# A change to a kernel

A Trainium2 kernel in raw Bass. Each change is traced through the code before it is run; then its result is given, and at the end why.

## The inputs

From the reference program:

~~~python
D_MODEL = 1024
BATCH = 1
SEQ = 256
DEPTH = 2
N_HEADS = 16
QK_NOPE_DIM = 64
QK_ROPE_DIM = 32
QK_DIM = QK_NOPE_DIM + QK_ROPE_DIM
V_HEAD_DIM = 64
Q_LORA_RANK = 384
KV_LORA_RANK = 256
ROPE_THETA = 10000.0
Q_BLOCK = 128
HYENA_WIDTH = 1024
HYENA_ORDER = 2
SHORT_CONV_WIDTH = 3
FILTER_EMB_DIM = 33
FILTER_HIDDEN = 64
DECAY_TARGET = 1e-2
FAST_DECAY_PCT = 0.3
SLOW_DECAY_PCT = 1.5
N_EXPERTS = 16
EC_CAPACITY_FACTOR = 2
EXPERT_FF = 1408
N_BRANCHES = 2
RMS_EPS = 1e-6
COL_Q = 0
COL_KV = COL_Q + Q_LORA_RANK
COL_KROPE = COL_KV + KV_LORA_RANK
COL_HYENA = COL_KROPE + QK_ROPE_DIM
COL_GATE = COL_HYENA + (HYENA_ORDER + 1) * HYENA_WIDTH
IN_COLS = COL_GATE + N_BRANCHES * D_MODEL
kernel_name = "hybrid_mla_hyena_ec_moe_encoder"
~~~

The reference program's inputs, by name, type and shape:

~~~text
x: float32 [1, 256, 1024]
norm1_w: float32 [2, 1024]
w_in: float32 [2, 1024, 5792]
q_a_norm_w: float32 [2, 384]
w_q_b: float32 [2, 384, 1536]
kv_a_norm_w: float32 [2, 256]
w_kv_b: float32 [2, 256, 2048]
q_norm_w: float32 [2, 96]
k_norm_w: float32 [2, 96]
short_conv_w: float32 [2, 3, 3072]
short_conv_b: float32 [2, 3072]
filt_w1: float32 [2, 33, 64]
filt_b1: float32 [2, 64]
filt_freq1: float32 [2, 64]
filt_w2: float32 [2, 64, 64]
filt_b2: float32 [2, 64]
filt_freq2: float32 [2, 64]
filt_w3: float32 [2, 64, 2048]
filt_skip: float32 [2, 2, 1024]
w_attn_branch: float32 [2, 1024, 1024]
w_hyena_branch: float32 [2, 1024, 1024]
w_out: float32 [2, 1024, 1024]
norm2_w: float32 [2, 1024]
router_w: float32 [2, 1024, 16]
expert_w_gate: float32 [2, 16, 1024, 1408]
expert_w_up: float32 [2, 16, 1024, 1408]
expert_w_down: float32 [2, 16, 1408, 1024]
~~~

## The kernel

This version passes the check below. Parts that the changes do not touch are left out, as marked.

~~~python
from contextlib import ExitStack
import concourse.bass as bass
from concourse import mybir
F32 = mybir.dt.float32
ALU = mybir.AluOpType
ACT = mybir.ActivationFunctionType
AX = mybir.AxisListType
ds = bass.ds
P = 128
D, S, DEPTH = 1024, 256, 2
SB, DB = S // P, D // P
NH, NOPE, ROPE, VD = 16, 64, 32, 64
QK = NOPE + ROPE
HALF = ROPE // 2
QR, KVR = 384, 256
LAT = QR + ROPE + KVR
QB, KVB = QR // P, KVR // P
E, FF = 16, 1408
CAP = 2 * S // E
GROUP = P // CAP
NG = E // GROUP
CT = P // CAP
FB = 3
FT = FB * P
NF_TILES = FF // P
TILES = [[FB * j + b for j in range(CT) if FB * j + b < NF_TILES] for b in range(FB)]
QW = [min(FT, FF - FT * j) for j in range(CT)]
ROWS_LAST = CAP * len(TILES[FB - 1])
NF = 384
HW = 512
QC = 256
# ... lines 32 to 37 stand in the diff
UNIT = DB * 512
SLOT_AT = (0, 4096, 9856, 13952, 18176)
RING = len(SLOT_AT)
ROWS_HOMES = 3
SLOT = DB * FF
M1AT = 8192
M2AT = M1AT + DB * LAT
IA = DB + 1
UP_TAIL = 5
A_COLS = IA * FF
GBU = 2 * SLOT - A_COLS
SPARE = 3584
REGION = 12 * 1024 + SPARE + DB * S + 3072
SCR = NF_TILES * D + A_COLS - REGION
UNIT_HOMES = ((4, 0, 1, 2, 3, 4, 0, 1, 2, 3, 4, 0, 1, 2, 5, 6, 7),
              (1, 0, 2, 1, 0, 2, 1, 0, 2, 5, 6, 1, 0, 2, 5, 6, 7))
UNIT_ORDER = ((2, 3, 4, 5, 6, 7, 8, 9, 10, 11, 12, 13, 14, 15, 16),
              (2, 3, 4, 5, 6, 7, 8, 11, 9, 10, 12, 13, 14, 15, 16))
def unit_loads(L, n):
    home = UNIT_HOMES[L][n]
    return UNIT_HOMES[0].count(home) * L + UNIT_HOMES[L][0:n + 1].count(home)
def uT_block(b):
    return b // 4 % 3 * DB + b // 12 * 4 + b % 4
SPEC_AT = 2 * SLOT - 8 * D
FILTER_AT = SLOT_AT[2]
SPARE_FROM = E - GROUP
FILTER_STEPS = ((0, 1), (2, 3), (4, 5), (None, 6))
C_ID = 0
C_COS = P
C_SIN = C_COS + SB * HALF
C_IOTA = C_SIN + SB * HALF
C_ONES = C_IOTA + P
C_EPS = C_ONES + 1
C_SUM = C_EPS + 1
C_F = C_SUM + E
C_IF = C_F + NF
C_FEAT = C_IF + 4 * P
C_TRI = C_FEAT + S
C_N = C_TRI + P
NK = NF // 4
KSC = QR + KVR
TWO_PI = 6.283185307179586
TWO_PI_PARTS = (6.28125, 0.0019350051879882812, 3.0199159795074593e-07)
ROUND = 12582912.0
PI_BELOW = 3.1415925
V_N1, V_QA, V_KVA = 0, DB, DB + QB
V_CW = V_KVA + KVB
V_CB = V_CW + 3 * 24
V_SKIP = V_CB + 24
V_FB1 = V_SKIP + 16
V_N = V_FB1 + 4
W_N2, W_RT = 0, DB
EP = 32
W_N = DB + DB * EP
def build(nc, x, vecs, fvecs, qkw_in, consts_in, decay_in, w_lat, w_q_b, units_in,
          filt12, filt3, filt3_next, w_ga, w_gbu, w_down, w_down_last, out):
    with ExitStack() as ctx:
        def sb(name, cols):
            return ctx.enter_context(nc.sbuf_tensor(name, [P, cols], F32))
# ... lines 97 to 103 stand in the diff
        xt = sb("x", SB * D)
        xnT_t = sb("xnT", DB * S)
        uT_t = region[:, REGION:REGION + 24 * S]
        late = sb("late", FT + 80)
        cst = sb("consts", C_N)
        vec = sb("vec", V_N)
        fvec = sb("fvec", W_N)
        qkw = sb("qkw", 2 * QK)
        small = sb("small", 344)
        ps_t = ctx.enter_context(nc.psum_tensor("ps", [P, 8, 512], F32))
        def bank(b, n=512, off=0, rows=P, row0=0):
            return ps_t[row0:row0 + rows, b, off:off + n]
        ident = cst[:, C_ID:C_ID + P]
        x3 = xt[:, :].rearrange("p (b d) -> p b d", b=SB)
        xnT = xnT_t[:, :].rearrange("p (i s) -> p i s", i=DB)
        xn2 = xnT_t[:, :].rearrange("p (b d) -> p b d", b=SB)
        uT = uT_t[:, :].rearrange("p (c s) -> p c s", s=S)
        aT = aT_t[:, :].rearrange("p (i s) -> p i s", s=S)
        xw = R[:, 0:DB * S].rearrange("p (i s) -> p i s", i=DB)
        q_t = R[:, 0:SB * NH * QK].rearrange("p (b c) -> p b c", b=SB)
        q4 = R[:, 0:SB * NH * QK].rearrange("p (b h c) -> p b h c", b=SB, h=NH)
        k0 = SB * NH * QK
        k4 = R[:, k0:2 * k0].rearrange("p (b h c) -> p b h c", b=SB, h=NH)
        v_t = R[:, 2 * k0:2 * k0 + SB * D].rearrange("p (b c) -> p b c", b=SB)
        w3 = (R[:, 8192:8192 + 2048], ring[:, FILTER_AT:FILTER_AT + 1024])
        w12 = (R[0:64, 10240:10432], qkw[0:64, :])
        h2T = (R[:, 10432:10432 + P], ring[:, FILTER_AT + 4096:FILTER_AT + 4096 + S])
        h1T = (R[0:64, 10688:10688 + S], xnT_t[0:64, 960:960 + S])
        rr = (R[0:64, 10944:10944 + 768], xnT_t[0:64, 192:960])
        habs = (R[:, 10688:11712], xnT_t[:, 1024:2048])
        spec = [t.rearrange("p (n b c) -> p n b c", n=2, b=4) for t in (R[:, 0:8192], ring[:, SPEC_AT:2 * SLOT])]
        z_t = R[:, 8192:10240].rearrange("p (h b c) -> p h b c", h=2, b=SB)
        ab = R[0:NK, 10240:12288].rearrange("p (k c) -> p k c", k=4)
        lat = W[:, 0:SB * LAT].rearrange("p (b c) -> p b c", b=SB)
        latT = W[:, SB * LAT:SB * LAT + 5 * S].rearrange("p (i s) -> p i s", s=S)
        p_t = W[:, 0:1024].rearrange("p (t b k) -> p t b k", t=2, b=SB)
        pT_t = W[:, 1024:2048].rearrange("p (t b k) -> p t b k", t=2, b=SB)
        qkT = W[:, 2048:3072].rearrange("p (t c) -> p t c", t=2)
        decay = [t.rearrange("p (b c) -> p b c", b=SB) for t in
                 (region[:, 12 * 1024:12 * 1024 + 2048], ring[:, FILTER_AT + 2048:FILTER_AT + 4096])]
        hflt = ([W[:, i * 1024:(i + 1) * 1024].rearrange("p (b c) -> p b c", b=SB) for i in range(2)],
                [spec[1][:, 1, 0:SB, HW:D], xnT_t[:, 0:1024].rearrange("p (b c) -> p b c", b=SB)])
        terms = W[0:NK, 0:2048].rearrange("p (k c) -> p k c", k=4)
        yf = region[0:NK, 12 * 1024:12 * 1024 + 2048].rearrange("p (k c) -> p k c", k=4)
        gm_t = W[:, 1024:2048].rearrange("p (t c) -> p t c", t=2)
        qsq = uT_t[:, 3072:6144].rearrange("p (b h c) -> p b h c", b=SB, h=NH)
        ksq = aT_t[:, :].rearrange("p (b h c) -> p b h c", b=SB, h=NH)
        rpA = uT_t[:, 3072:3584].rearrange("p (h t c) -> p h t c", h=NH, t=2)
        rpB = uT_t[:, 3584:4096].rearrange("p (h t c) -> p h t c", h=NH, t=2)
# ... lines 153 to 163 stand in the diff
        picked = o_sb[:, 2 * S:2 * S + SB * E]
        top8 = late[0:E, FT:FT + 8]
        aff = late[:, FT + 16:FT + 16 + SB * E].rearrange("p (b e) -> p b e", b=SB)
        pos = late[:, FT + 48:FT + 48 + SB * E].rearrange("p (b e) -> p b e", b=SB)
        ones = cst[:, C_ONES:C_ONES + 1]
        n1 = small[:, 0:4]
        lr = small[:, 4:12]
        r2 = small[:, 340:344]
        ssqk = small[:, 12:76]
        rqk = small[:, 76:140]
        kr = small[:, 140:204].rearrange("p (b t c) -> p b t c", b=SB, t=2)
        krA = small[:, 204:268].rearrange("p (b t c) -> p b t c", b=SB, t=2)
        kss = small[:, 268:270]
        nmax = small[:, 270:274]
        rsum = small[:, 274:278]
        n2 = small[:, 278:282]
        lmax = small[:, 282:286]
        kt = small[:, 286:288]
        n2b = small[:, 336:338]
        hsum, hinv, hskip = small[:, 288:304], small[:, 304:320], small[:, 320:336]
        krB = uT_t[:, 2600:2664].rearrange("p (b t c) -> p b t c", b=SB, t=2)
        qsq_rows = uT_t[:, 3072:6144].rearrange("p (r c) -> p r c", c=QK)
        ksq_rows = aT_t[:, :].rearrange("p (r c) -> p r c", c=NOPE)
        pos_flat = late[:, FT + 48:FT + 48 + SB * E]
        sg = [ring[:, M1AT + i * 512:M1AT + (i + 1) * 512] for i in range(3)]
        sg += [region[:, 12 * 1024 + 2048 + i * 512:12 * 1024 + 2560 + i * 512] for i in range(3)]
        sg += [W[:, 2048 + i * 512:2560 + i * 512] for i in range(2)]
        m1 = ring[:, M1AT:M2AT].rearrange("p (i c) -> p i c", i=DB)
        m2 = [t.rearrange("p (i c) -> p i c", i=QB) for t in
              (ring[:, M2AT:M2AT + QB * NH * QK], region[:, 8192:8192 + QB * NH * QK])]
        def unit(L, n):
            home = UNIT_HOMES[L][n]
            if home >= RING:
                return R[:, (home - RING) * UNIT:(home - RING + 1) * UNIT]
            return ring[:, SLOT_AT[home]:SLOT_AT[home] + UNIT]
        def unit8(L, n):
            return unit(L, n).rearrange("p (i c) -> p i c", i=DB)
        def second_home(L, e):
            return e % 2 == 1 or (L < DEPTH - 1 and e == E - 2)
        wg_a = (ring[:, GBU:2 * SLOT], region[:, NF_TILES * D:NF_TILES * D + A_COLS])
        wg = [[a[:, i * FF:(i + 1) * FF] for i in range(DB)] for a in wg_a]
        wgbu = ring[:, 0:GBU]
        wu = [[a[:, DB * FF:A_COLS]] + [ring[:, i * FF:(i + 1) * FF] for i in range(DB - 1)] for a in wg_a]
        wd = R[:, 0:NF_TILES * D].rearrange("p (r d) -> p r d", r=NF_TILES)
        wd_last = R[:, 0:NF_TILES * D].rearrange("p (c r d) -> p c r d", c=D // QC, r=NF_TILES)
        names = """one_dve half_dve consts_in dft_in vec_in fvec_in qkw_in filt_in decay_in wqb_in filt3_in wgbu_in wga_third_in wga_last_in wu_tail_in out_done
        norm1_rms r_dve r2_dve xT_psum xw_dve xw_act r_psum xnT_dve lat_psum lat_rms lat_ready latT_psum latT_dve latT_act
        filt_psum arg_dve sin_act q_psum q_act kv_psum kv_dve ksq_act qkss_dve qkrms_act qw_pool kw_pool rqk_dve qkr_pool qkw_scaled qk_ready
        proj_psum conv_act conv_dve
        qkT_psum qkT_act score_psum max_dve exp_act p_dve pT_psum pT_dve pv_psum oT_act
        f3_psum h_dve habs_act habs_pool dft_psum hsum_psum hodd_act spec_dve
# ... lines 215 to 221 stand in the diff
        x_in = [sem(f"x_in{t}") for t in range(SB)]
        wlat_in = [sem(f"wlat_in{k}") for k in range(2)]
        wd_in = [sem(f"wd_in{b}") for b in range(5)]
        wga_in = [sem(f"wga_in{i}") for i in range(2)]
        unit_in = [sem(f"unit_in{i}") for i in range(RING + ROWS_HOMES)]
        block = ctx.enter_context(nc.Block())
        @block.sync
        def _(sp):
            for L in range(DEPTH):
                def unit_is_used(n):
                    if n == 0:
                        sp.wait_ge(s["kv_psum"], (L + 1) * 8)
                    elif n < 7:
                        sp.wait_ge(s["proj_psum"], L * 24 + 4 * n)
                    elif n < 11:
                        sp.wait_ge(s["gate_psum"], L * 8 + (4 if n < 9 else 8))
                    elif n < 15:
                        sp.wait_ge(s["branch_psum"], L * 8 + (4 if n < 13 else 8))
                    else:
                        sp.wait_ge(s["wout_psum"], L * 4 + (3 if n == 15 else 4))
                if L == 0:
                    for t in range(SB):
                        sp.dma_start(x3[:, t], x[0, t * P:(t + 1) * P]).then_inc(x_in[t], 16)
                else:
                    sp.wait_ge(s["h_dve"], (L + 1) * 4)
                sp.wait_ge(s["up_done"], L * E + FREE)
                for k in range(2):
                    cols = slice(DB * LAT // 2 * k, DB * LAT // 2 * (k + 1))
                    sp.dma_start(ring[:, M1AT + cols.start:M1AT + cols.stop], w_lat[L, :, cols]).then_inc(wlat_in[k], 16)
                def load_unit(n):
                    sp.dma_start(unit(L, n), units_in[L, n]).then_inc(unit_in[UNIT_HOMES[L][n]], 16)
                def load_q_up():
                    sp.dma_start(m2[L], w_q_b[L].rearrange("(i p) c -> p i c", p=P)).then_inc(s["wqb_in"], 16)
                load_unit(1)
                if L == 0:
                    load_q_up()
                load_unit(0)
                sp.dma_start(qkw[:, :], qkw_in[ds(L, 1), :].to_broadcast([P, 2 * QK])).then_inc(s["qkw_in"], 16)
                if L == 0:
                    sp.dma_start(cst[:, C_F:C_N], consts_in[:, C_F:C_N]).then_inc(s["dft_in"], 16)
                sp.wait_ge(s["xs_dve"], L * NG * 4 + FREE)
                sp.dma_start(fvec[:, :], fvecs[L]).then_inc(s["fvec_in"], 16)
                if L > 0:
                    sp.wait_ge(s["o_psum"], L * E + FREE)
                    load_q_up()
                def load_gate_a(e):
# ... lines 268 to 276 stand in the diff
                def load_gate_a_first(cols):
                    sp.dma_start(wg_a[0][:, cols], w_ga[L * E, :, cols]).then_inc(wga_in[0], 16)
                def load_gate_a_second(c0, c1):
                    cols = slice(c0 - NF_TILES * D, c1 - NF_TILES * D)
                    sp.dma_start(region[:, c0:c1], w_ga[L * E + 1, :, cols]).then_inc(wga_in[1], 16)
                def load_gate_a_third(cols, arrived):
                    sp.dma_start(wg_a[0][:, cols], w_ga[L * E + 2, :, cols]).then_inc(arrived, 16)
                def load_gate_a_last(cols, arrived):
                    sp.dma_start(wg_a[1][:, cols], w_ga[L * E + E - 1, :, cols]).then_inc(arrived, 16)
                def load_gate_b_up_last(e):
                    for cols, arrived in ((slice(0, (UP_TAIL - 1) * FF), "wgbu_in"), (slice((UP_TAIL - 1) * FF, GBU), "wu_tail_in")):
                        sp.dma_start(wgbu[:, cols], w_gbu[L * E + e, :, cols]).then_inc(s[arrived], 16)
                def load_down(e):
                    sp.dma_start(R[:, 0:NF_TILES * D], w_down[L * E + e]).then_inc(wd_in[0], 16)
                def load_down_block(e, b, arrived):
                    cols = slice(CT * D * b, CT * D * b + len(TILES[b]) * D)
                    sp.dma_start(R[:, cols], w_down[L * E + e, :, cols]).then_inc(arrived, 16)
                for n in UNIT_ORDER[L]:
                    home = UNIT_HOMES[L][n]
                    before = [m for m in range(n) if UNIT_HOMES[L][m] == home]
                    if L == 0 and n == 3:
                        sp.wait_ge(s["q_psum"], (L + 1) * 6)
                    if L > 0 and n == 2:
                        sp.wait_ge(s["lat_psum"], L + 1)
                    if L > 0 and n in (9, 10):
                        sp.wait_ge(s["pv_psum"], (L + 1) * (NH // 2))
                    if (L == 0 and n == 14) or n == 15 or n == 16:
                        sp.wait_ge(s["prod_dve"], L * 4 + (2 if n == 14 else 4))
                    if before:
                        unit_is_used(before[-1])
                    load_unit(n)
                if L == 0:
                    unit_is_used(9)
                    unit_is_used(10)
                else:
                    sp.wait_ge(s["prod_dve"], (L + 1) * 4)
                load_gate_a_first(slice(UNIT, A_COLS))
                unit_is_used(11)
                unit_is_used(12)
                sp.wait_ge(s["merged_dve"], L * 8 + 3)
                load_gate_b_up(0)
                sp.wait_ge(s["merged_dve"], L * 8 + 6)
                load_gate_a_second(12 * 1024, 12 * 1024 + SPARE)
                unit_is_used(13)
                load_gate_a_first(slice(0, UNIT))
                for b in range(FB):
                    unit_is_used(14 + b)
                    load_down_block(0, b, wd_in[0])
                    if b == 0:
                        sp.wait_ge(s["merged_dve"], (L + 1) * 8)
# ... lines 327 to 332 stand in the diff
                    sp.wait_ge(s["y_psum"], (L + 1) * 8)
                    sp.dma_start(cst[:, C_F:C_TRI], w_gbu[L * E + 1, :, CONST_AT:CONST_AT + C_TRI - C_F]).then_inc(s["wu_const_in"], 16)
                sp.wait_ge(s["xn2_act"], (L + 1) * SB)
                sp.wait_ge(s["x_held_psum"], L + 1)
                sp.dma_start(xt[:, :], w_gbu[L * E + 1, :, HELD_AT:GBU]).then_inc(s["wu_x_in"], 16)
                last_layer = L == DEPTH - 1
                for e in range(1, E):
                    if e == 1:
                        for k, (r0, r1) in enumerate(((0, 1), (1, 4), (4, 6))):
                            sp.wait_ge(s["gate_rows"], 3 * L + k + 1)
                            load_gate_a_third(slice(r0 * FF, r1 * FF), s["wga_third_in"])
                        sp.wait_ge(s["gate_a"], L * E + 1)
                        load_gate_a_third(slice(6 * FF, A_COLS), wga_in[0])
                    elif e < (E - 2 if last_layer else E - 3):
                        sp.wait_ge(s["gate_a"], L * E + e)
                        load_gate_a(e + 1)
                    elif last_layer and e == E - 1:
                        load_gate_a_last(slice(2 * FF, A_COLS), wga_in[1])
                    sp.wait_ge(s["up_done"], L * E + e + FREE)
                    (load_gate_b_up if e < E - 1 else load_gate_b_up_last)(e)
                    if last_layer and e == E - 2:
                        sp.wait_ge(s["gate_a"], L * E + e)
                        load_gate_a_last(slice(0, 2 * FF), s["wga_last_in"])
                    sp.wait_ge(s["o_psum"], L * E + e + FREE)
                    if e < E - 1:
                        load_down(e)
                        if not last_layer and e >= E - 3:
                            sp.wait_ge(s["gate_a"], L * E + e + 1)
                            load_gate_a(e + 1)
                    else:
                        for b, (c0, c1) in enumerate(((0, NF_TILES), (NF_TILES, 2 * NF_TILES), (2 * NF_TILES, 3 * NF_TILES),
                                                      (3 * NF_TILES, 4 * NF_TILES - 3), (4 * NF_TILES - 3, 4 * NF_TILES))):
                            cols = slice(c0 * QC, c1 * QC)
                            sp.dma_start(R[:, cols], w_down_last[L, :, cols]).then_inc(wd_in[b], 16)
            for k, cols in enumerate((slice(0, 2 * QC), slice(2 * QC, 3 * QC), slice(3 * QC, D))):
                sp.wait_ge(s["x_dve"], DEPTH * E * 4 + X_FREE - 2 + k)
                sp.dma_start(out[0, :, cols].rearrange("(b p) d -> p b d", p=P), x3[:, :, cols]).then_inc(s["out_done"], 16)
# ... lines 370 to 404 left out
        def _(pe):
# ... lines 406 to 414 left out
            def filter_hidden(L, k):
                if k == 0:
                    pe.wait_ge(s["dft_in"], 16)
                    pe.wait_ge(s["filt_in"], 16 * (L + 1))
                    mm(bank(7, S), w12[L][0:33, 0:P], cst[0:33, C_FEAT:C_FEAT + S],
# ... lines 420 to 424 left out
            def filter_time(L, it):
# ... lines 426 to 431 left out
                for t in range(SB):
                    if L == 0:
                        k = slice(64 * t, 64 * (t + 1))
                        h, w = h2T[L][k], w3[L][k, n * D + c * HW:n * D + (c + 1) * HW]
                    else:
                        k = slice(64 * n, 64 * (n + 1))
# ... lines 438 to 440 left out
            def basis(par, f):
                a = C_F + (2 * par + f) * NK
                return cst[:, a:a + NK]
# ... lines 444 to 481 left out
            for L in range(DEPTH):
# ... lines 483 to 515 left out
                def next_block():
# ... lines 517 to 523 left out
                    def rest():
                        half_block(b, 1).then_inc(s["proj_psum"], 1)
                    return rest
# ... lines 527 to 535 left out
                for i in range(5):
                    c0 = i * P if i < QB else QR + ROPE + (i - QB) * P
                    for t in range(SB):
                        m = tp(bank(2 + i // 2, P, (i % 2) * S + t * P), lat[:, t, c0:c0 + P], ident)
# ... lines 540 to 655 left out
                def from_spectrum(it):
# ... lines 657 to 659 left out
                    for j in range(4):
                        for par in range(2):
                            for f in range(2):
                                a = C_IF + (2 * par + f) * P
                                m = mm(bank(5 + j // 2, P, (j % 2) * S + par * P), yf[:, 2 * par + f, j * P:(j + 1) * P],
                                       cst[0:NK, a:a + P], start=f == 0, stop=f == 1)
                        if j % 2:
                            m.then_inc(s["y_psum"], 1)
                def branch(i, g):
# ... lines 669 to 674 left out
                    elif i < 2:
                        pe.wait_ge(s["post_dve"], (L + 1) * 4 + FREE)
                    elif g == 0:
# ... lines 678 to 760 left out
                def logits(t):
                    pe.wait_ge(s["lgT_dve"], 2 * L + t + 1)
                    mm(bank(5 + t, E, t * E), lgT[:, t * P:(t + 1) * P], cst[:, C_SUM:C_SUM + E],
# ... lines 764 to 785 left out
                pe.wait_ge(s["aff_dve"], (L + 1) * SB)
                for t in range(SB):
                    m = tp(bank(0, P, t * P, rows=E), aff[:, t], ident)
                m.then_inc(s["affT_psum"], 1)
# ... lines 790 to 792 left out
                m.then_inc(s["x_held_psum"], 1)
                pe.wait_ge(s["left_dve"], L + 1)
                for t in range(SB):
                    m = tp(bank(1, E, t * E), work[:, t * P:(t + 1) * P], ident[0:E, 0:E])
                m.then_inc(s["leftT_psum"], 1)
                pe.wait_ge(s["dft_in"], 16)
                pe.wait_ge(s["picked_dve"], L + 1)
                tri = cst[:, C_TRI:C_TRI + P]
                mm(bank(0, SB * E, S), tri, picked, start=True, stop=False)
                mm(bank(0, E, S + E), ones.to_broadcast([P, P]), picked[:, 0:E], start=False,
                   stop=True).then_inc(s["rank_psum"], 1)
                def group(g, last):
                    pe.wait_ge(s["pick_dve"], L * NG + g + 1)
                    pe.wait_ge(s["xn2_act"], (L + 1) * SB)
                    pe.wait_ge(s["o_act"], L * E + g * GROUP + FREE)
                    pe.wait_ge(s["o_dve"], L * E + g * GROUP + FREE)
                    def picked_rows(b):
                        if b >= 2:
                            pe.wait_ge(s["xs_dve"], 4 * (L * NG + g) + b - 1 + FREE)
                        for i in (2 * b, 2 * b + 1):
                            for t in range(SB):
                                m = mm(bank(b % 2, P, (i % 2) * P), xn2[:, t, i * P:(i + 1) * P], pick[:, t],
                                       start=t == 0, stop=t == SB - 1)
                        m.then_inc(s["xs_psum"], 1)
                    picked_rows(0)
                    picked_rows(1)
                    if g:
                        picked_rows(2)
                        picked_rows(3)
                    for q in range(GROUP):
                        e = g * GROUP + q
                        n = L * E + e
                        def product(b, w, i):
                            for j in range(CT):
# ... lines 827 to 832 stand in the diff
                                       row[:, c0:c0 + QW[j]], start=i == 0, stop=i == DB - 1)
                            return m
                        home = int(second_home(L, e))
                        if home == 0:
                            pe.wait_ge(wga_in[0], L * 8 * E + 8 * e + 32)
                        elif L < DEPTH - 1 and e >= E - 2:
                            pe.wait_ge(wga_in[1], 8 * E + 16 * (e - E) + 96)
                        else:
                            pe.wait_ge(wga_in[1], L * (8 * E + 80) + 8 * (e - 1) + 80)
                        ahead = FILTER_STEPS[q]
                        if q == 2:
                            pe.wait_ge(s["wga_third_in"], 48 * (L + 1))
                        if L == DEPTH - 1 and last and q == GROUP - 1:
                            pe.wait_ge(s["wga_last_in"], 16)
                        pe.wait_ge(s["sil_act"], n + FREE)
                        for i in range(DB):
                            if e == 0 and i == 4:
                                picked_rows(2)
                                picked_rows(3)
                            if q == 0 and i % 2 == 0:
                                pe.wait_ge(s["xs_dve"], 4 * (L * NG + g) + i // 2 + 1 + FREE)
                            m = product(2, wg[home], i)
                            if e == 0 and i in (0, 3, 5):
                                m.then_inc(s["gate_rows"], 1)
                        m.then_inc(s["gate_done"], 1)
                        if last and L < DEPTH - 1 and ahead[0] is not None:
                            filter_ahead(L + 1, ahead[0], n)
                        pe.wait_ge(s["hid_dve"], n + FREE)
                        product(3, wu[home], 0).then_inc(s["gate_a"], 1)
                        pe.wait_ge(s["wgbu_in"], 16 * (L * E + 1 + e))
                        for i in range(1, DB):
                            if last and q == GROUP - 1 and i == UP_TAIL:
                                pe.wait_ge(s["wu_tail_in"], 16 * (L + 1))
# ... lines 866 to 871 stand in the diff
                        if last and L < DEPTH - 1 and q >= 2:
                            pe.wait_ge(s["spec_dve"], (L + 1) * 12 + 3 * q)
                        if e == HELD:
                            pe.wait_ge(s["x_dve"], n * 4 + X_FREE)
                        pe.wait_ge(s["gsel_dve"], n + 1)
                        for t in range(SB):
                            m = tp(bank(0 if e < HELD else 4, P, t * P), gsel[:, t], ident)
                        m.then_inc(s["gselT_psum"], 1)
                        pe.wait_ge(s["hid_dve"], n + 1 + FREE)
                        for b in range(FB):
                            r = CAP * len(TILES[b])
                            m = tp(bank(1 if e < HELD else 5, r, b * P), hid_e[0:r, b * P:(b + 1) * P], ident[0:r, 0:r])
                        m.then_inc(s["hT_psum"], 1)
                        if last and L < DEPTH - 1:
                            filter_ahead(L + 1, ahead[1], n)
                            if q < GROUP - 1:
                                filter_banks_read(L + 1, ahead[1])
                        pe.wait_ge(s["hT_dve"], n + 1)
                        pe.wait_ge(s["o_act"], n + FREE)
                        pe.wait_ge(s["o_dve"], n + FREE)
                        pe.wait_ge(wd_in[0], 16 * (L * (E + FB - 1) + e + FB))
                        if last and q == GROUP - 1:
                            last_output(n)
                            return
                        if e < HELD:
                            pe.wait_ge(s["gselT_act"], n + 1)
                        for b in range(FB):
                            for c in range(2):
# ... lines 900 to 915 left out
                def to_tokens(n, k, t, c):
                    if n - L * E < HELD:
                        mm(bank(4 + k), gselT[:, t * P:(t + 1) * P], o_sb[:, c * 512:(c + 1) * 512],
                           start=False, stop=n - L * E == HELD - 1).then_inc(s["y2_psum"], 1)
                        return
                    pe.wait_ge(s["x_dve"], n * 4 + max(k - 1, 0) + X_FREE)
                    mm(bank(6 + k % 2), gselT[:, t * P:(t + 1) * P], o_sb[:, c * 512:(c + 1) * 512],
                       start=True, stop=True).then_inc(s["y2_psum"], 1)
                def last_output(n):
# ... lines 925 to 931 left out
                    def quarter_to_tokens(c):
                        pe.wait_ge(s["x_dve"], n * 4 + max(c - 1, 0) + X_FREE)
                        for t in range(SB):
                            m = mm(bank(6 + c % 2, QC, t * QC), gselT[:, t * P:(t + 1) * P], o_sb[:, c * QC:(c + 1) * QC],
                                   start=True, stop=True)
                        m.then_inc(s["y2_psum"], 1)
# ... lines 938 to 971 left out
        def _(act):
# ... lines 973 to 980 left out
            eps = cst[:, C_EPS:C_EPS + 1]
            act.dma_start(cst[:, 0:C_F], consts_in[:, 0:C_F]).then_inc(s["consts_in"], 16)
# ... lines 983 to 986 left out
            for L in range(DEPTH):
# ... lines 988 to 1015 left out
                def hidden_sine(M, k):
# ... lines 1017 to 1019 left out
                    elif M > 0:
# ... lines 1021 to 1041 left out
                for t in range(SB):
                    af(uT_t[:, t * KSC:t * KSC + QR], bank(4 + 2 * t, QR), ACT.Square, accum_out=lr[:, t:t + 1])
                    af(uT_t[:, t * KSC + QR:t * KSC + QR + KVR], bank(5 + 2 * t, KVR), ACT.Square,
# ... lines 1045 to 1057 left out
                qsq_flat = uT_t[:, 3072:6144]
# ... lines 1059 to 1158 left out
                scaled_copies(1, 1)
                squares(1, 1)
                root(1)
                scaled_copies(1, 3)
                for t in range(SB):
                    act.wait_ge(s["lmax_dve"], L * SB + t + 1)
                    af(aff[:, t], bank(5 + t, E, t * E), ACT.Exp, bias=lmax[:, t:t + 1],
                       scale=n2[:, t:t + 1], accum_out=lmax[:, 2 + t:3 + t]).then_inc(s["lexp_act"], 1)
                normed(1)
                def filter_ahead(M, k):
                    if k < 2:
                        hidden_sine(M, k)
                        return
                    if k >= 3:
                        odd_filter(M, k - 3, (6, 0))
                    if k < 6:
                        abs_h(M, k - 2)
                def expert(e, last, ahead=(), held=False):
                    n = L * E + e
                    act.wait_ge(s["gate_done"], n + 1 + FREE)
                    act.wait_ge(s["hid_dve"], n + FREE)
                    af(sil[:, 0:2 * P], bank(2, 2 * P), ACT.Silu)
                    af(sil[0:ROWS_LAST, 2 * P:FT], bank(2, P, 2 * P, rows=ROWS_LAST),
                       ACT.Silu).then_inc(s["sil_act"], 1)
                    if ahead and ahead[0] is not None:
                        filter_ahead(L + 1, ahead[0])
                        if ahead[0] == 0:
                            act.wait_ge(s["gate_a"], n + 1)
# ... lines 1187 to 1192 stand in the diff
                    if last:
                        act.wait_ge(s["o_quarter_psum"], L * 3 + 1)
                        af(o_sb[:, 0:QC], bank(5, QC), ACT.Copy).then_inc(s["o_first_act"], 1)
                        if L < DEPTH - 1:
                            load_sqrt_table()
                        act.wait_ge(s["o_psum"], n + 1 + FREE)
                        af(o_sb[:, 3 * QC:D], bank(4, QC), ACT.Copy).then_inc(s["o_act"], 1)
                    else:
                        act.wait_ge(s["o_psum"], n + 1 + FREE)
                        af(o_sb[:, 0:512], bank(0), ACT.Copy).then_inc(s["o_act"], 1)
                if L == DEPTH - 1:
                    for e in range(HELD):
                        expert(e, False, held=True)
                    with act.Fori(HELD, E - 1) as e:
                        expert(e, False)
                    expert(E - 1, True)
                else:
                    act.wait_ge(s["post_dve"], (L + 1) * 4 + FREE)
                    load_filter_hidden(L + 1)
                    act.dma_start(vec[:, :], vecs[L + 1]).then_inc(s["vec_in"], 16)
                    for e in range(HELD):
                        expert(e, False, held=True)
                    with act.Fori(HELD, SPARE_FROM) as e:
                        expert(e, False)
                    for e in range(SPARE_FROM, E):
                        expert(e, e == E - 1, FILTER_STEPS[e - SPARE_FROM])
        @block.vector
        def _(dve):
# ... lines 1221 to 1231 left out
            def sine_argument(L, k):
                dve.wait_ge(s["filt_psum"], 2 * L + k + 1)
                a, turns, rest = (rr[L][:, i * S:(i + 1) * S] for i in range(3))
# ... lines 1235 to 1242 left out
                for part in TWO_PI_PARTS:
                    stt(rest, turns, -part, src, ALU.mult, ALU.add)
                    dve.drain()
                    src = rest
                ts(rest, rest, PI_BELOW, -PI_BELOW, ALU.min, ALU.max).then_inc(s["arg_dve"], 1)
# ... lines 1248 to 1258 left out
            def filter_parts(L, it, banks, sums):
                n, c = it // 2, it % 2
                cs = slice(c * HW, (c + 1) * HW)
# ... lines 1262 to 1295 left out
            for L in range(DEPTH):
# ... lines 1297 to 1343 left out
                cos2 = cst[:, C_COS:C_COS + SB * HALF].rearrange("p (b c) -> p b c", b=SB)
                sin2 = cst[:, C_SIN:C_SIN + SB * HALF].rearrange("p (b c) -> p b c", b=SB)
# ... lines 1346 to 1366 left out
                for t in range(SB):
                    c = slice(32 + 16 * t, 48 + 16 * t)
# ... lines 1369 to 1512 left out
                def affinities(t):
# ... lines 1514 to 1516 left out
                    ts(aff[:, t], aff[:, t], lmax[:, 2 + t:3 + t], None, ALU.mult).then_inc(s["aff_dve"], 1)
# ... lines 1518 to 1534 left out
                dve.wait_ge(s["affT_psum"], L + 1)
# ... lines 1536 to 1542 left out
                m.then_inc(s["left_dve"], 1)
                dve.wait_ge(s["leftT_psum"], L + 1)
                ts(picked, bank(1, SB * E), 0.0, None, ALU.is_lt).then_inc(s["picked_dve"], 1)
                dve.wait_ge(s["rank_psum"], L + 1)
# ... lines 1547 to 1549 left out
                def group(g, last, first=False):
                    for t in range(SB):
                        m = tt(pick[:, t].rearrange("p (q c) -> p q c", q=GROUP),
                               cst[:, C_IOTA:C_IOTA + P].rearrange("p (q c) -> p q c", q=GROUP),
                               pos[:, t, ds(g * GROUP, GROUP)].unsqueeze(2).to_broadcast([P, GROUP, CAP]),
                               ALU.is_equal)
                    m.then_inc(s["pick_dve"], 1)
                    for b in range(4):
                        dve.wait_ge(s["xs_psum"], 4 * (L * NG + g) + b + 1)
                        tt(xs[:, 2 * b:2 * b + 2], bank(b % 2, S).rearrange("p (i c) -> p i c", i=2),
                               fvec[:, W_N2 + 2 * b:W_N2 + 2 * b + 2].unsqueeze(2).to_broadcast([P, 2, P]),
                               ALU.mult).then_inc(s["xs_dve"], 1)
                    for q in range(GROUP):
                        e = g * GROUP + q
                        n = L * E + e
                        for t in range(SB):
                            m = ts(gsel[:, t], cst[:, C_IOTA:C_IOTA + P], pos[:, t, ds(e, 1)],
                                   aff[:, t, ds(e, 1)], ALU.is_equal, ALU.mult)
                        m.then_inc(s["gsel_dve"], 1)
                        if last and L < DEPTH - 1 and FILTER_STEPS[q][0] is not None:
                            filter_ahead(L + 1, FILTER_STEPS[q][0])
                        dve.wait_ge(s["sil_act"], n + 1 + FREE)
                        dve.wait_ge(s["up_done"], n + 1 + FREE)
                        tt(hid_e[:, 0:2 * P], sil[:, 0:2 * P], bank(3, 2 * P), ALU.mult)
                        tt(hid_e[0:ROWS_LAST, 2 * P:FT], sil[0:ROWS_LAST, 2 * P:FT],
                           bank(3, P, 2 * P, rows=ROWS_LAST), ALU.mult).then_inc(s["hid_dve"], 1)
                        dve.wait_ge(s["hT_psum"], n + 1)
                        held = first and q < HELD
                        copy(hT[:, 0:2 * P + ROWS_LAST], bank(1 if held else 5, 2 * P + ROWS_LAST)).then_inc(s["hT_dve"], 1)
                        if last and L < DEPTH - 1:
                            filter_ahead(L + 1, FILTER_STEPS[q][1])
                        if last and q == GROUP - 1:
                            last_output(n)
                            return
                        dve.wait_ge(s["o_psum"], n + 1 + FREE)
# ... lines 1585 to 1593 stand in the diff
                            else:
                                tt(xc, xc, bank(6 + k % 2), ALU.add).then_inc(s["x_dve"], 1)
                def last_output(n):
                    def added(c):
                        dve.wait_ge(s["y2_psum"], n * 4 + c + 1)
                        xc = x3[:, :, c * QC:(c + 1) * QC]
                        tt(xc, xc, bank(6 + c % 2).rearrange("p (t c) -> p t c", t=SB), ALU.add).then_inc(s["x_dve"], 1)
                    dve.wait_ge(s["o_quarter_psum"], L * 3 + 2)
                    copy(o_sb[:, QC:2 * QC], bank(4, QC)).then_inc(s["o_second_dve"], 1)
                    added(0)
                    dve.wait_ge(s["o_quarter_psum"], L * 3 + 3)
                    copy(o_sb[:, 2 * QC:3 * QC], bank(5, QC)).then_inc(s["o_dve"], 1)
                    for c in range(1, 4):
                        added(c)
                group(0, False, True)
                with dve.Fori(1, NG - 1) as g:
                    group(g, False)
                group(NG - 1, True)
def constants():
    import numpy as np
    th = np.pi * (2 * np.arange(NK)[:, None] + 1) / NF
    t = np.arange(S)[None, :]
    half_order = np.concatenate([np.arange(0, S, 2), np.arange(1, S, 2)])
    fwd = np.concatenate([np.cos(th * t), -np.sin(th * t)])
    g = th * (t + S // 2)
    ci, si = 2 / NF * np.cos(g), -2 / NF * np.sin(g)
    c = np.zeros((P, C_N), np.float32)
    c[:, C_ID:C_ID + P] = np.eye(P)
    for par in range(2):
        c[:, C_F + 2 * NK * par:C_F + 2 * NK * (par + 1)] = fwd.T[par::2]
# ... lines 1624 to 1640 left out
    c[:, C_TRI:C_TRI + P] = np.arange(P)[:, None] <= np.arange(P)[None]
# ... lines 1642 to 1648 left out
def kernel(**inputs):
# ... lines 1650 to 1653 left out
    def cols(v):
# ... lines 1655 to 1663 left out
    vecs = np.concatenate([cols(a["norm1_w"]), cols(a["q_a_norm_w"]), cols(a["kv_a_norm_w"]),
                           cols(a["short_conv_w"].reshape(DEPTH, -1)), cols(a["short_conv_b"]),
                           cols(a["filt_skip"].reshape(DEPTH, -1)), small], 2)
    router = np.pad(k_major(a["router_w"]), ((0, 0), (0, 0), (0, 0), (0, EP - E)))
    fvecs = np.concatenate([cols(a["norm2_w"]), router.reshape(DEPTH, P, -1)], 2)
    qkw = np.concatenate([a["q_norm_w"], a["k_norm_w"]], 1)
# ... lines 1670 to 1675 left out
    def half(w, c0):
        return w[..., c0:c0 + HW].reshape(DEPTH, P, UNIT)
# ... lines 1678 to 1692 left out
    feed = {
# ... lines 1694 to 1697 left out
        "w_ga": np.concatenate([w_gate, w_up[:, :, 0:FF]], 2), "w_gbu": w_up[:, :, FF:],
# ... lines 1699 to 1710 left out
~~~

## The check

Each version is built for the chip and then run in the instruction-level simulator with its race detector on. The run must end, and the outputs must be finite and agree with the reference within bounds. A version can fail by a data race, a semaphore race, a deadlock, NaN or inf, wrong values, a read of memory that it has not written, or a refusal by the build. The simulator fills memory that was never written with NaN and refuses most reads of bytes that still belong to an earlier tile.

## Change 1, to the kernel above

~~~diff
--- before.py
+++ after.py
@@ -32,6 +32,8 @@
 HELD = 2
 HELD_AT = 5 * FF + 2 * FT
 CONST_AT = 4 * FF
+EXTRA_AT = 5 * FF
+EXTRA = HELD_AT - EXTRA_AT
 EPS = 1e-6
 FREE = 1
 X_FREE = 3
@@ -97,7 +99,7 @@
         def sem(name):
             return ctx.enter_context(nc.semaphore(name))
         ring = sb("ring", 2 * SLOT)
-        region = sb("region", REGION + 24 * S)
+        region = sb("region", REGION + SCR + 2048 + FT + EXTRA)
         R = region[:, 0:12 * 1024]
         aT_t = region[:, 12 * 1024 + SPARE:12 * 1024 + SPARE + DB * S]
         W = region[:, 12 * 1024 + SPARE + DB * S:12 * 1024 + SPARE + DB * S + 3072]
@@ -153,11 +155,12 @@
         mT = uT_t[:, 2048:4096].rearrange("p (i s) -> p i s", s=S)
         xs = uT_t[:, SCR:SCR + 1024].rearrange("p (i c) -> p i c", i=DB)
         o_sb = uT_t[:, SCR + 1024:SCR + 2048]
-        gsel = uT_t[:, SCR + 2048:SCR + 2304].rearrange("p (b c) -> p b c", b=SB)
-        gselT = uT_t[:, SCR + 2304:SCR + 2560]
-        sil = uT_t[:, SCR + 2560:SCR + 2560 + FT]
+        gsel = o_sb[:, S:2 * S].rearrange("p (b c) -> p b c", b=SB)
+        sil = uT_t[:, SCR + 2048:SCR + 2048 + FT]
+        gselT = sil[:, 0:S]
         hid_e = sil
-        pick = uT_t[:, SCR + 2560 + FT:SCR + 2816 + FT].rearrange("p (b c) -> p b c", b=SB)
+        pick = o_sb[:, 0:S].rearrange("p (b c) -> p b c", b=SB)
+        extra = region[:, REGION + SCR + 2048 + FT:REGION + SCR + 2048 + FT + EXTRA]
         hT = late[:, 0:FT]
         lgT = o_sb[:, 3 * S:4 * S]
         work = o_sb[0:E, S:2 * S]
@@ -215,7 +218,7 @@
         zT_psum z_act zf_psum odd_act b_dve prod_dve yf_dve y_psum post_dve
         gate_psum branch_psum sig_act merged_dve
         wout_psum xmid_dve n2_dve norm2_rms xn2_act xn2T_psum xn2T_dve xn2T_act lgT_psum lgT_dve lg_psum lmax_dve lexp_act
-        aff_dve affT_psum left_dve leftT_psum picked_dve rank_psum x_held_psum wu_x_in wu_const_in
+        aff_dve affT_psum left_dve leftT_psum picked_dve rank_psum x_held_psum wu_x_in wu_extra_in wu_const_in
         pick_dve xs_psum xs_dve gsel_dve gselT_psum gselT_act gate_rows gate_a gate_done up_done sil_act hid_dve hT_psum hT_dve
         o_quarter_psum o_psum o_act o_first_act o_dve o_second_dve y2_psum x_dve""".split()
         s = {n: sem(n) for n in names}
@@ -268,9 +271,9 @@
                     home = int(second_home(L, e))
                     sp.dma_start(wg_a[home], w_ga[L * E + e]).then_inc(wga_in[home], 16)
                 def load_gate_b_up(e):
-                    cols = slice(0, HELD_AT if e == 1 else GBU)
+                    cols = slice(0, EXTRA_AT if e == 1 else GBU)
                     if e == 1 and L == DEPTH - 1:
-                        rest = slice(CONST_AT + C_TRI - C_F, HELD_AT)
+                        rest = slice(CONST_AT + C_TRI - C_F, EXTRA_AT)
                         cols = slice(0, CONST_AT)
                         sp.dma_start(wgbu[:, rest], w_gbu[L * E + e, :, rest]).then_inc(s["wu_const_in"], 16)
                     sp.dma_start(wgbu[:, cols], w_gbu[L * E + e, :, cols]).then_inc(s["wgbu_in"], 16)
@@ -327,6 +330,7 @@
                         load_gate_a_second(REGION - 3072, REGION + 2048)
                 load_gate_a_second(NF_TILES * D, 12 * 1024)
                 load_gate_a_second(REGION + 2048, REGION + SCR)
+                sp.dma_start(extra, w_gbu[L * E + 1, :, EXTRA_AT:HELD_AT]).then_inc(s["wu_extra_in"], 16)
                 sp.wait_ge(s["lgT_psum"], (L + 1) * SB)
                 load_gate_a_second(12 * 1024 + SPARE, REGION - 3072)
                 if L == DEPTH - 1:
@@ -827,6 +831,8 @@
                                 row, c0 = w[i], j * FT
                                 if b == 3 and e == 1 and i >= DB - 2 and (i == DB - 1 or j >= 2):
                                     row, c0 = xt, (i - 1) * FF - HELD_AT + j * FT
+                                elif b == 3 and e == 1 and i == DB - 2:
+                                    row, c0 = extra, j * FT
                                 elif b == 3 and e == 1 and i == DB - 3 and j < 3 and L == DEPTH - 1:
                                     row, c0 = cst, C_F + j * FT
                                 m = mm(bank(b, QW[j], rows=CAP, row0=CAP * j), xs[:, i, q * CAP:(q + 1) * CAP],
@@ -866,6 +872,7 @@
                             if e == 1 and i == DB - 3 and L == DEPTH - 1:
                                 pe.wait_ge(s["wu_const_in"], 32)
                             if e == 1 and i == DB - 2:
+                                pe.wait_ge(s["wu_extra_in"], 16 * (L + 1))
                                 pe.wait_ge(s["wu_x_in"], 16 * (L + 1))
                             m = product(3, wu[home], i)
                         m.then_inc(s["up_done"], 1)
@@ -1187,6 +1194,7 @@
                             load_filter_out(L + 1)
                             load_decay(L + 1)
                     act.wait_ge(s["gselT_psum"], n + 1)
+                    act.wait_ge(s["hT_psum"], n + 1)
                     af(gselT, bank(0 if held else 4, S), ACT.Copy).then_inc(s["gselT_act"], 1)
                     if ahead:
                         filter_ahead(L + 1, ahead[1])
@@ -1585,9 +1593,9 @@
                         copy(o_sb[:, 512:1024], bank(1)).then_inc(s["o_dve"], 1)
                         for k in range(4):
                             t, c = k // 2, k % 2
+                            dve.wait_ge(s["y2_psum"], n * 4 + k + 1)
                             if held and q < HELD - 1:
                                 continue
-                            dve.wait_ge(s["y2_psum"], n * 4 + k + 1)
                             xc = x3[:, t, c * 512:(c + 1) * 512]
                             if held:
                                 copy(xc, bank(4 + k)).then_inc(s["x_dve"], HELD)
~~~

### Trace

1. Diff hunks in order.
   - Constants: `EXTRA_AT = 5*FF` = 7040 and `EXTRA` = 7808 - 7040 = 768.
   - `region`: width becomes `REGION + SCR + 2048 + FT + EXTRA`.
   - Views: `gsel` and `pick` move into `o_sb`, `sil` moves down, `gselT` becomes `sil[:, 0:S]`, and `extra` is new.
   - Names: semaphore `wu_extra_in`.
   - `load_gate_b_up`: for e == 1 it stops at column 7040.
   - SP: one new DMA into `extra` per layer.
   - PE `product`: for row i == 6 of e == 1, j < 2 is read from `extra`.
   - PE: new wait on `wu_extra_in`.
   - ACT: new wait on `hT_psum` before the `gselT` copy.
   - DVE: the `y2_psum` wait moves above the `continue`.

2. Sizes. FF = 1408, SLOT = 11264, A_COLS = 12672, GBU = 9856. REGION = 12288 + 3584 + 2048 + 3072 = 20992. SCR = 11264 + 12672 - 20992 = 2944. The old region is 20992 + 6144 = 27136 columns. The new one is 20992 + 2944 + 2048 + 384 + 768 = 27136. There is no growth, and `uT_t` with its 24*S = 6144 columns still fits exactly.

3. Views in `uT_t` columns: `xs` 2944..3968, `o_sb` 3968..4992, `sil` 4992..5376, `extra` 5376..6144. `pick` is 3968..4224, `gsel` 4224..4480 and `gselT` 4992..5248. Within `o_sb`, `work` shares `gsel`'s columns, `picked` is 512..544 and `lgT` is 768..1024. `mT` (2048..4096) overlaps the first 128 columns of `pick`.

4. Does the weight row split match? Up row i sits at ring column (i-1)*1408, so row 6 is 7040..8448. For j = 0 and 1 the columns are 7040..7808, which is `extra[0:768]` with c0 = 0 and 384. For j = 2 the first branch gives 5*1408 - 7808 + 768 = 0 in `xt`. For j = 3 it gives 384, width 256. Row 7 starts at 6*1408 - 7808 = 640, after 384 + 256. Every column is supplied once. The `elif` requires i == 6 and is reached only for j < 2.

5. Does the shortened load still cover row 5? It occupies 5632..7040. In layer 0, `slice(0, 7040)` covers it. In layer 1, C_TRI - C_F = 384 + 512 + 256 = 1152, so `rest` is 6784..7040. That is the 256 columns of j = 3, and `cst` supplies j < 3. `wu_const_in` still gets two increments of 16, matching the wait for 32. `wgbu_in` still gets one increment for e = 1.

6. Who else touches `extra`'s bytes? They are `uT` blocks 21..23 (`uT_block(21)` = 16 + 4 + 1 = 21). The DMA is issued after `unit_is_used(16)`, which waits for `wout_psum` L*4+4, and after the wait `merged_dve` (L+1)*8. The merge takes both branches, so the hyena product that reads these blocks precedes it. No printed writer from there to e == 1's up product lands in 5376..6144, since `sil` ends at 5376. The scratch of `squares(1, 1)` is in lines left out, so its place cannot be checked. In layer 1 the earlier reader is layer 0's e = 1 product, long finished.

7. Is the arrival guarded? There is one DMA per layer, +16 each, and PE waits `wu_extra_in` for 16*(L+1) at i == 6 before `product(3, wu[home], i)`. The layer 1 DMA cannot be in flight beside layer 0's. The Trainium skill (DMA page) says the full count of 16 means all data landed. The source slice and `extra` are both 128 x 768 fp32.

8. `pick` in `o_sb`, group 0. DVE writes it after waiting `rank_psum`, which PE issues after the output projection, so `mT` has been read. PE reads it in `picked_rows(0..3)`; the last two run at i == 4 of expert 0's gate. ACT first writes `o_sb[:, 0:512]` after `o_psum` of expert 0, later in PE order. The tensor engine page states that matmuls complete in program order, so those reads are finished.

9. `pick` for groups 1 to 3. DVE writes after expert 4g-1, whose loop waits `y2_psum` up to n*4+4. PE's reads of `o_sb` are then complete, and those followed the ACT and DVE copies. With g > 0 PE runs all four `picked_rows` before the first expert, so `pick` is dead before `o_sb` is overwritten.

10. `gsel`. For expert 0 it overwrites `work`, but DVE has waited `leftT_psum`. For expert 1, could DVE write while PE still reads `o_sb` of expert 0? With the old placement, q = 0 (`held and q < HELD - 1`) would skip all four waits. The moved line makes DVE wait y2_psum = 1, 2, 3, 4 first. `to_tokens` increments in the held branch too, so the counts exist. For expert 2 the waits are 5..8, for expert 15 of layer 0 the `added` waits reach 64, which precede layer 1. ACT's `o_sb` write for the same expert follows PE's transpose of `gsel` through `o_psum` or `o_quarter_psum`. DVE's quarter copy over 256..512 waits `o_quarter_psum`, also later.

11. `gselT` over `sil`/`hid_e`. In expert n, ACT writes `sil`, DVE forms `hid_e` in place, and PE transposes it and increments `hT_psum` to n+1. ACT now waits `hT_psum` n+1 before `af(gselT, ...)`. Therefore neither DVE's read or write nor PE's transpose overlaps the copy. DVE waits the same n+1, so no offset is missing.

12. Can ACT's next `sil` write strike `gselT` while `to_tokens` of expert n reads it? ACT waits `gate_done` n+2 there. The printed gate and up loops of the next expert contain no `to_tokens`, so its call lies in expert n's tail (lines 900 to 915 are left out), before the next gate product in PE order. For the last expert, `last_output` returns before any later gate.

13. Deadlock from the added ACT wait? Between `gselT_psum` and `hT_psum` PE waits only `hid_dve`, which needs `sil_act` and `up_done`. ACT gave `sil_act` earlier and `up_done` is already passed. In the last group of layer 0, ACT's `ahead[0]` work precedes this wait and its `ahead[1]` work follows it; PE's `filter_ahead(L + 1, ahead[1], n)` comes after `hT_psum`. PE's wait on `gselT_act` for held experts also comes after `hT_psum`. No cycle closes.
   The new DVE wait in expert 0 needs PE's `to_tokens`, whose inputs `o_act` and `o_dve` are issued before it. It closes too.

14. PSUM banks with the later copy. For held experts, ACT reads bank 0 while DVE may read bank 1, and PE waits `gselT_act` before writing bank 0 again. For others the banks are 4 and 5. No bank number changes. The guard in `last_output` for bank 4 is left out, but the copy still precedes `o_first_act` in ACT order.

15. Weighing. The riskiest new access is the sharing of `sil` by `gselT`, closed by `act.wait_ge(s["hT_psum"], n + 1)` and by `gate_done` for the next write. Next is `gsel` in `o_sb` for expert 1, closed by the moved `y2_psum` wait. What remains is unseen norm scratch that might touch `extra`. No fault follows from the printed lines, so the forecast is that the version passes.

Verdict before the run: it passes the check (chance of passing: 87 in 100).

### Result

The version passed the check. It also gave the right result on a Trainium2 chip.

## Why change 1 passed

A near version was refused by the build:

~~~text
AssertionError: ran out of SBUF while allocating tensor qkw (dt.float32[128, 192]); need 768B, have 128B (base=229216, top=229344)
  line 1714, in kernel: build(nc, *args)
  line 113, in build: qkw = sb("qkw", 2 * QK)
  line 98, in sb: return ctx.enter_context(nc.sbuf_tensor(name, [P, cols], F32))
~~~

From that version to this one (the hunks that bear on the fault; 4 others are left out):

~~~diff
--- before.py
+++ after.py
@@ -33,5 +33,5 @@
 HELD_AT = 5 * FF + 2 * FT
 CONST_AT = 4 * FF
-EXTRA_AT = CONST_AT + 3 * FT
+EXTRA_AT = 5 * FF
 EXTRA = HELD_AT - EXTRA_AT
 EPS = 1e-6
@@ -100,5 +100,5 @@
             return ctx.enter_context(nc.semaphore(name))
         ring = sb("ring", 2 * SLOT)
-        region = sb("region", REGION + SCR + 2048 + S + FT + EXTRA)
+        region = sb("region", REGION + SCR + 2048 + FT + EXTRA)
         R = region[:, 0:12 * 1024]
         aT_t = region[:, 12 * 1024 + SPARE:12 * 1024 + SPARE + DB * S]
@@ -157,9 +157,9 @@
         o_sb = uT_t[:, SCR + 1024:SCR + 2048]
         gsel = o_sb[:, S:2 * S].rearrange("p (b c) -> p b c", b=SB)
-        gselT = uT_t[:, SCR + 2048:SCR + 2304]
-        sil = uT_t[:, SCR + 2304:SCR + 2304 + FT]
+        sil = uT_t[:, SCR + 2048:SCR + 2048 + FT]
+        gselT = sil[:, 0:S]
         hid_e = sil
         pick = o_sb[:, 0:S].rearrange("p (b c) -> p b c", b=SB)
-        extra = region[:, REGION + SCR + 2304 + FT:REGION + SCR + 2304 + FT + EXTRA]
+        extra = region[:, REGION + SCR + 2048 + FT:REGION + SCR + 2048 + FT + EXTRA]
         hT = late[:, 0:FT]
         lgT = o_sb[:, 3 * S:4 * S]
@@ -1194,4 +1195,5 @@
                             load_decay(L + 1)
                     act.wait_ge(s["gselT_psum"], n + 1)
+                    act.wait_ge(s["hT_psum"], n + 1)
                     af(gselT, bank(0 if held else 4, S), ACT.Copy).then_inc(s["gselT_act"], 1)
                     if ahead:
~~~

The tightest place is space. Both the kernel before the change and this version allocate `region` with 27136 columns: before, REGION 20992 + 24 * S = 6144; now, REGION 20992 + SCR 2944 + 2048 + FT 384 + EXTRA 768. In the near version EXTRA was 7808 - 6784 = 1024, and `gselT` had its own S = 256 columns. That gives 27648 columns, 512 more, or 2048 B per partition. Its message says `qkw` needs 768 B and has 128 B. With 2048 B back there are 2176 B, so by arithmetic on these sizes 1408 B remain after `qkw`, and `small` takes 344 * 4 = 1376 B. Either saving of 1024 B alone would let `qkw` in but leave only 384 B for `small` (not run).

`EXTRA_AT = 5 * FF` gives one saving and `gselT = sil[:, 0:S]` the other. The second makes the `gselT` copy overwrite `hid_e`, which PE still transposes. `act.wait_ge(s["hT_psum"], n + 1)` orders the copy after those reads; without it a race is likely (not run). For `gsel` in `o_sb`, the moved `y2_psum` wait protects expert 0's output from expert 1's write. The rule is from the code and the message: allocations must fit, and shared bytes need an ordered last reader.

The trace in hindsight. Step 2's sum decided that space holds, and steps 10 and 11 closed the sharing. One step is false. Step 12 says "ACT waits `gate_done` n+2 there". The wait is `n + 1 + FREE`, so for the next expert, with FREE = 1, it is n+3. The ordering it argues still holds. Step 12 also placed the `to_tokens` call from left-out lines, step 6 left the norm scratch near `extra` open, and step 14 left a bank 4 guard open. The passing run, with its race detector, reports no fault at any of these places in that run.

To carry over. When a change shares or moves scratch to fit a nearly full SBUF, add the exact columns through every later allocation, then find the wait that orders the last reader of the shared bytes before the new writer.
